# Late modulation blocks: contraction over D moved from TensorE to VectorE partial sums with a short cross-partition matmul

A Trainium2 kernel in raw Bass, reviewed for correctness before it was run.

## The reference

~~~python
import jax, jax.numpy as jnp
from jax import lax
import numpy as np
D_MODEL = 1024
BATCH = 1
SEQ = 128
DEPTH = 1
DEC_BATCH = 1
DEC_SEQ = 1024
PAST_LEN = 256
GRID_W = 64
EPS = 1e-6
HG_HEADS = 4
HG_DK = 128
HG_DV = 128
HG_KW = HG_HEADS * HG_DK
HG_VW = HG_HEADS * HG_DV
HG_CHUNK = 32
LRU_W = D_MODEL // 2
LRU_BLOCKS = 8
LRU_BW = LRU_W // LRU_BLOCKS
CONV_W = 4
LRU_C = 8.0
PK_HEADS = 8
N_KEYS = 128
N_EXPERTS = N_KEYS * N_KEYS
PK_TOPK = 16
PK_DQ = 256
PK_DH = PK_DQ // 2
PK_TOKEN_BLOCK = 128
IN_SIZES = (HG_KW, HG_KW, HG_KW, HG_VW, HG_VW, LRU_W, LRU_W, D_MODEL, D_MODEL)
IN_W = sum(IN_SIZES)
IN_SPLITS = tuple(sum(IN_SIZES[:i + 1]) for i in range(len(IN_SIZES) - 1))
kernel_name = 'hybrid_hgrn2_rglru_peer_diffusion_step'
def _rmsnorm(x, w):
    xf = x.astype(jnp.float32)
    y = xf * lax.rsqrt(jnp.mean(xf * xf, axis=-1, keepdims=True) + EPS)
    return (y * w.astype(jnp.float32)).astype(x.dtype)
def _flip(t):
    return jnp.flip(t, axis=1)
def _to_col_major(t):
    b, n, w = t.shape
    rows = n // GRID_W
    return t.reshape(b, rows, GRID_W, w).transpose(0, 2, 1, 3).reshape(b, n, w)
def _to_row_major(t):
    b, n, w = t.shape
    rows = n // GRID_W
    return t.reshape(b, GRID_W, rows, w).transpose(0, 2, 1, 3).reshape(b, n, w)
def _hgrn2_scan(q, k, v, logf, s0):
    b, n, h, _ = q.shape
    nc = n // HG_CHUNK
    def chunks(t):
        return t.astype(jnp.float32).reshape(b, nc, HG_CHUNK, h, t.shape[-1])
    q, k, v, logf = chunks(q), chunks(k), chunks(v), chunks(logf)
    cum = jnp.cumsum(logf, axis=2)
    tot = cum[:, :, -1:]
    q_dec = q * jnp.exp(cum)
    k_inv = k * jnp.exp(-cum)
    k_end = k * jnp.exp(tot - cum)
    lower = jnp.tril(jnp.ones((HG_CHUNK, HG_CHUNK), dtype=bool))
    att = jnp.where(lower, jnp.einsum('bcthk,bcshk->bchts', q_dec, k_inv), 0.0)
    o_intra = jnp.einsum('bchts,bcshv->bcthv', att, v)
    ds = jnp.einsum('bcshk,bcshv->bchkv', k_end, v)
    decay = jnp.exp(tot[:, :, 0])
    def step(s, inp):
        d, dsc = inp
        return d[..., None] * s + dsc, s
    s_fin, s_prev = lax.scan(step, s0.astype(jnp.float32),
                             (jnp.moveaxis(decay, 1, 0), jnp.moveaxis(ds, 1, 0)))
    o_inter = jnp.einsum('bcthk,bchkv->bcthv', q_dec, jnp.moveaxis(s_prev, 0, 1))
    return (o_intra + o_inter).reshape(b, n, h, -1), s_fin
def _lin_combine(left, right):
    a1, b1 = left
    a2, b2 = right
    return a1 * a2, a2 * b1 + b2
def _rglru(y, w_r, b_r, w_i, b_i, lam, h0):
    b, n, w = y.shape
    yb = y.reshape(b, n, LRU_BLOCKS, LRU_BW)
    r = jax.nn.sigmoid(jnp.einsum('bngi,gij->bngj', yb, w_r.astype(jnp.float32)).reshape(b, n, w)
                       + b_r.astype(jnp.float32))
    i = jax.nn.sigmoid(jnp.einsum('bngi,gij->bngj', yb, w_i.astype(jnp.float32)).reshape(b, n, w)
                       + b_i.astype(jnp.float32))
    log_a = -LRU_C * jax.nn.softplus(-lam.astype(jnp.float32)) * r
    a = jnp.exp(log_a)
    u = jnp.sqrt(-jnp.expm1(2.0 * log_a)) * (i * y)
    u = u.at[:, 0].add(a[:, 0] * h0.astype(jnp.float32))
    _, hs = lax.associative_scan(_lin_combine, (a, u), axis=1)
    return hs, hs[:, -1]
def _short_conv(x, w, bias):
    n = x.shape[1]
    left = CONV_W // 2
    xp = jnp.pad(x, ((0, 0), (left, CONV_W - 1 - left), (0, 0)))
    out = xp[:, 0:n] * w[0]
    for j in range(1, CONV_W):
        out = out + xp[:, j:j + n] * w[j]
    return out + bias
def _mixer(h, p, lb, hg_s0, lru_s0, col_major):
    b, n, _ = h.shape
    f32 = jnp.float32
    z = h @ p['w_in']
    q, f_fw, f_bw, v, g, xr, xg, ga, gb = jnp.split(z, IN_SPLITS, axis=-1)
    def heads(t):
        return t.astype(f32).reshape(b, n, HG_HEADS, -1)
    q = jax.nn.silu(heads(q))
    v = heads(v)
    def forget(f_raw, lb_dir):
        f = lb_dir + (1.0 - lb_dir) * jax.nn.sigmoid(f_raw.astype(f32))
        return heads(1.0 - f), heads(jnp.log(f))
    k_fw, lf_fw = forget(f_fw, lb[0])
    k_bw, lf_bw = forget(f_bw, lb[1])
    o_fw, s_fw = _hgrn2_scan(q, k_fw, v, lf_fw, hg_s0[:, 0])
    o_bw, s_bw = _hgrn2_scan(_flip(q), _flip(k_bw), _flip(v), _flip(lf_bw), hg_s0[:, 1])
    o = o_fw + _flip(o_bw)
    o = _rmsnorm(o, p['hg_norm']) * jax.nn.silu(heads(g))
    y_a = o.reshape(b, n, HG_VW).astype(h.dtype) @ p['w_branch_a']
    xr = xr.astype(f32)
    if col_major:
        xr = _to_col_major(xr)
    xc = _short_conv(xr, p['lru_conv_w'].astype(f32), p['lru_conv_b'].astype(f32))
    h_fw, e_fw = _rglru(xc, p['lru_w_r'][0], p['lru_b_r'][0], p['lru_w_i'][0], p['lru_b_i'][0],
                        p['lru_lambda'][0], lru_s0[:, 0])
    h_bw, e_bw = _rglru(_flip(xc), p['lru_w_r'][1], p['lru_b_r'][1], p['lru_w_i'][1], p['lru_b_i'][1],
                        p['lru_lambda'][1], lru_s0[:, 1])
    hr = h_fw + _flip(h_bw)
    if col_major:
        hr = _to_row_major(hr)
    y_b = (hr.astype(h.dtype) * jax.nn.gelu(xg)) @ p['w_branch_b']
    merged = jax.nn.sigmoid(ga) * y_a + jax.nn.sigmoid(gb) * y_b
    return (merged @ p['w_out'],
            jnp.stack([s_fw, s_bw], axis=1),
            jnp.stack([e_fw, e_bw], axis=1))
def _peer(h, p):
    b, n, d = h.shape
    t = b * n
    ht = h.reshape(t, d)
    qh = (ht @ p['pk_w_q']).astype(jnp.float32).reshape(t, PK_HEADS, 2, PK_DH)
    s = jnp.einsum('thpd,phkd->pthk', qh, p['pk_sub_keys'].astype(jnp.float32))
    sv, si = lax.top_k(s, PK_TOPK)
    cand = (sv[0][..., :, None] + sv[1][..., None, :]).reshape(t, PK_HEADS, PK_TOPK * PK_TOPK)
    cidx = (si[0][..., :, None] * N_KEYS + si[1][..., None, :]).reshape(t, PK_HEADS, PK_TOPK * PK_TOPK)
    best, pos = lax.top_k(cand, PK_TOPK)
    eidx = jnp.take_along_axis(cidx, pos, axis=-1)
    gate = jax.nn.softmax(best, axis=-1)
    nb = t // PK_TOKEN_BLOCK
    u_tab, v_tab = p['pk_u'], p['pk_v']
    def block(args):
        hb, eb, gb = args
        act = jax.nn.gelu(jnp.einsum('td,thkd->thk', hb, u_tab[eb]).astype(jnp.float32))
        return jnp.einsum('thk,thkd->td', (gb * act).astype(hb.dtype), v_tab[eb])
    out = lax.map(block, (ht.reshape(nb, PK_TOKEN_BLOCK, d),
                          eidx.reshape(nb, PK_TOKEN_BLOCK, PK_HEADS, PK_TOPK),
                          gate.reshape(nb, PK_TOKEN_BLOCK, PK_HEADS, PK_TOPK)))
    return out.reshape(b, n, d)
def _layer(x, cond, p, lb, hg_s0, lru_s0, col_major):
    m = (jax.nn.silu(cond.astype(jnp.float32)) @ p['w_mod'].astype(jnp.float32)
         + p['b_mod'].astype(jnp.float32))
    sh1, sc1, g1, sh2, sc2, g2 = jnp.split(m[:, None, :].astype(x.dtype), 6, axis=-1)
    h = _rmsnorm(x, p['norm1']) * (1.0 + sc1) + sh1
    mix, hg_fin, lru_fin = _mixer(h, p, lb, hg_s0, lru_s0, col_major)
    x = x + g1 * mix
    h = _rmsnorm(x, p['norm2']) * (1.0 + sc2) + sh2
    x = x + g2 * _peer(h, p)
    return x, hg_fin, lru_fin
def setup_inputs(seed: int = 0) -> dict:
    key = jax.random.key(seed)
    ks = jax.random.split(key, 32)
    D = D_MODEL
    def nrm(k, shape, s):
        return jax.random.normal(k, shape, jnp.float32) * s
    a_c = jax.random.uniform(ks[18], (DEPTH, 2, LRU_W), jnp.float32, 0.9, 0.999)
    sig = a_c ** (1.0 / LRU_C)
    lru_lambda = jnp.log(sig) - jnp.log1p(-sig)
    return {
        'x_prompt': nrm(ks[0], (BATCH, SEQ, D), 1.0),
        'x_sample': nrm(ks[1], (DEC_BATCH, DEC_SEQ, D), 1.0),
        'state_hgrn': nrm(ks[2], (DEC_BATCH, DEPTH, 2, HG_HEADS, HG_DK, HG_DV), 0.5),
        'state_rglru': nrm(ks[3], (DEC_BATCH, DEPTH, 2, LRU_W), 0.5),
        'c': nrm(ks[4], (DEC_BATCH, D), 1.0),
        'c_ctx': nrm(ks[5], (D,), 1.0),
        'w_mod': nrm(ks[6], (DEPTH, D, 6 * D), 0.5 * D ** -0.5),
        'b_mod': nrm(ks[7], (DEPTH, 6 * D), 0.01),
        'norm1': 1.0 + nrm(ks[8], (DEPTH, D), 0.02),
        'w_in': nrm(ks[9], (DEPTH, D, IN_W), D ** -0.5),
        'hg_lb_logits': nrm(ks[10], (2, DEPTH + 1, HG_KW), 0.5),
        'hg_norm': 1.0 + nrm(ks[11], (DEPTH, HG_DV), 0.02),
        'lru_conv_w': nrm(ks[12], (DEPTH, CONV_W, LRU_W), CONV_W ** -0.5),
        'lru_conv_b': nrm(ks[13], (DEPTH, LRU_W), 0.01),
        'lru_w_r': nrm(ks[14], (DEPTH, 2, LRU_BLOCKS, LRU_BW, LRU_BW), LRU_BW ** -0.5),
        'lru_b_r': nrm(ks[15], (DEPTH, 2, LRU_W), 0.01),
        'lru_w_i': nrm(ks[16], (DEPTH, 2, LRU_BLOCKS, LRU_BW, LRU_BW), LRU_BW ** -0.5),
        'lru_b_i': nrm(ks[17], (DEPTH, 2, LRU_W), 0.01),
        'lru_lambda': lru_lambda,
        'w_branch_a': nrm(ks[19], (DEPTH, HG_VW, D), HG_VW ** -0.5),
        'w_branch_b': nrm(ks[20], (DEPTH, LRU_W, D), LRU_W ** -0.5),
        'w_out': nrm(ks[21], (DEPTH, D, D), D ** -0.5),
        'norm2': 1.0 + nrm(ks[22], (DEPTH, D), 0.02),
        'pk_w_q': nrm(ks[23], (DEPTH, D, PK_HEADS * PK_DQ), D ** -0.5),
        'pk_sub_keys': nrm(ks[24], (DEPTH, 2, PK_HEADS, N_KEYS, PK_DH), PK_DH ** -0.5),
        'pk_u': nrm(ks[25], (DEPTH, N_EXPERTS, D), D ** -0.5),
        'pk_v': nrm(ks[26], (DEPTH, N_EXPERTS, D), PK_HEADS ** -0.5),
        'norm_f': 1.0 + nrm(ks[27], (D,), 0.02),
    }
def reference(x_prompt, x_sample, state_hgrn, state_rglru, c, c_ctx, w_mod, b_mod, norm1, w_in,
              hg_lb_logits, hg_norm, lru_conv_w, lru_conv_b, lru_w_r, lru_b_r, lru_w_i, lru_b_i,
              lru_lambda, w_branch_a, w_branch_b, w_out, norm2, pk_w_q, pk_sub_keys, pk_u, pk_v,
              norm_f):
    lb_all = jnp.cumsum(jax.nn.softmax(hg_lb_logits.astype(jnp.float32), axis=1), axis=1)
    xp, xs = x_prompt, x_sample
    cond_ctx = c_ctx[None, :]
    n_ctx = x_prompt.shape[0]
    hg_new, lru_new = [], []
    for l in range(DEPTH):
        p = {'w_mod': w_mod[l], 'b_mod': b_mod[l], 'norm1': norm1[l], 'w_in': w_in[l],
             'hg_norm': hg_norm[l], 'lru_conv_w': lru_conv_w[l], 'lru_conv_b': lru_conv_b[l],
             'lru_w_r': lru_w_r[l], 'lru_b_r': lru_b_r[l], 'lru_w_i': lru_w_i[l],
             'lru_b_i': lru_b_i[l], 'lru_lambda': lru_lambda[l], 'w_branch_a': w_branch_a[l],
             'w_branch_b': w_branch_b[l], 'w_out': w_out[l], 'norm2': norm2[l],
             'pk_w_q': pk_w_q[l], 'pk_sub_keys': pk_sub_keys[l], 'pk_u': pk_u[l], 'pk_v': pk_v[l]}
        lb = lb_all[:, l]
        hg0 = jnp.zeros((n_ctx, 2, HG_HEADS, HG_DK, HG_DV), jnp.float32)
        lr0 = jnp.zeros((n_ctx, 2, LRU_W), jnp.float32)
        xp, hg_fin, lru_fin = _layer(xp, cond_ctx, p, lb, hg0, lr0, False)
        hg_new.append(hg_fin)
        lru_new.append(lru_fin)
        xs, _, _ = _layer(xs, c, p, lb, state_hgrn[:, l], state_rglru[:, l], True)
    y_prompt = _rmsnorm(xp, norm_f)
    y_sample = _rmsnorm(xs, norm_f)
    new_state_hgrn = jnp.stack(hg_new, axis=1)
    new_state_rglru = jnp.stack(lru_new, axis=1)
    return (y_prompt, y_sample, new_state_hgrn, new_state_rglru)
_drawn_inputs = setup_inputs
def setup_inputs(seed=0):
    import zlib
    import numpy as np
    out = dict(_drawn_inputs(seed))
    spreads = {}
    factors = {'state_hgrn': 25.897,
     'state_rglru': 3.644,
     'norm1': 3.446,
     'hg_norm': 8.0,
     'lru_b_r': 41.112,
     'lru_b_i': 31.492,
     'norm2': 23.061,
     'norm_f': 9.453,
     'lru_conv_b': 4.316}
    for name, (base, spread) in spreads.items():
        noise = np.random.default_rng([zlib.crc32(name.encode()), seed]).standard_normal(out[name].shape)
        drawn = base * np.exp(spread * noise) if base else spread * noise
        out[name] = __import__('jax').numpy.asarray(drawn.astype(out[name].dtype))
    for name, factor in factors.items():
        out[name] = (out[name] * factor).astype(out[name].dtype)
    return out
~~~

## The kernel before

This version passed the check below.

Parts that the change does not touch are left out, as marked.

~~~python
from contextlib import ExitStack
import numpy as np
import concourse.bass as bass
from concourse import mybir
ALU = mybir.AluOpType
ACT = mybir.ActivationFunctionType
F32 = mybir.dt.float32
I32 = mybir.dt.int32
U32 = mybir.dt.uint32
AX_X = mybir.AxisListType.X
P = 128
D = 1024
KD = D // P
N_CTX = 128
N_LAT = 1024
T = N_CTX + N_LAT
TILES = T // P
NCH = 3
CH = T // NCH
GRID_W = 64
GRID_H = N_LAT // GRID_W
EPS = 1e-6
HEADS = 4
CHUNK = 32
CPT = P // CHUNK
NCK = T // CHUNK
LRU_C = 8.0
MODW = 6 * D
MODC = MODW // 512
MOD1 = 2 * D // 512
PK_HEADS = 8
TOPK = 16
NKEYS = 128
NEG = -3.0e38
RING = 8
ROUNDS = PK_HEADS * TOPK // RING
PAIRS = PK_HEADS // 2
RPP = ROUNDS // PAIRS
DVE_HEAD = 29
GATE_STEPS = 6
LRU_STEP = 11
GRP = 2
P_LB, P_CW, P_CB, P_BR, P_BI, P_LAM, P_HN, P_H0, NPAR = 0, 4, 8, 9, 11, 13, 15, 16, 18
B_FF, B_Q, B_FB, B_XR, B_V, B_GATES, B_G, B_XG, B_SSQ = 0, 1, 2, 3, 4, 5, 9, 10, 11
W_BLOCKS = (B_FF, B_Q, B_FB, B_XR, B_V, B_G, B_XG)
NB = len(W_BLOCKS)
ZC = (B_SSQ + 1) * NCH
TI = 2 * TILES
A_HT = 0
A_OA = A_HT + KD * T
A_HB = A_OA + HEADS * T
A_W = A_HB + HEADS * T
A_BUF = A_W + NB * D
XR_W = T + 8
A_S = A_BUF + 17 * T + XR_W
NS = 12
A_ATT = A_S + NS * P
A_KET = A_ATT + 4 * P
A_SM = A_KET + 2 * CPT * P
A_WRI = A_SM + T + CHUNK
A_S0 = A_WRI + 4 * P
A_SF = A_S0 + 2 * P
A_END = A_SF + 2 * P
A_MG = A_BUF
A_WM = A_W
WM = 24 * P
A_SIG = A_MG + KD * T
A_WO = A_END - KD * D
A_MOD = A_SIG + 4 * CH
assert A_MOD + KD * 512 + 4 * 512 <= A_WO
A_X = A_WM
A_WQ = 0
A_KEY = A_WQ + 16 * D
A_RING = A_W
A_B = A_RING + RING * 2 * D
assert A_KEY + 16 * P <= A_RING and A_WM + 2 * WM <= A_BUF and A_X + 6 * D <= A_BUF
assert A_B >= A_MG + KD * T and A_B + 8 * D + 64 <= A_WO
def late_chunk(c):
    return (B_G, B_XG)[c // NCH], c % NCH
def wait_alone(eng, sem, value):
    eng.wait_ge(sem, value)
    eng.nop(nofuse=True)
class Chain:
    def __init__(self, eng, sem, base=0):
        self.eng, self.sem, self.base, self.n = eng, sem, base, 0
    def __call__(self, ins, alone=False):
        self.n += 1
        ins.then_inc(self.sem, 1)
        if alone:
            wait_alone(self.eng, self.sem, self.base + self.n)
        else:
            self.eng.wait_ge(self.sem, self.base + self.n)
def build(nc, xT, x_tok, cT, w_mod, b_mod, n1T, w_in, par, wri, s0, w_mg, w_out, n2, nf, w_q, keys,
          uv, y_out, hg_out, lru_out, mod_d, x1_d):
    ctx = ExitStack()
    sb = lambda name, shape, dt=F32: nc.alloc_sbuf_tensor(name, shape, dt)
    sem = lambda name: nc.alloc_semaphore(name)
    AR = sb("arena", [P, A_END])
    ident = sb("ident", [P, P])
    ones = sb("ones", [P, P])
    zero = sb("zero", [P, P])
    mask_f = sb("mask_f", [P, P])
    mask_b = sb("mask_b", [P, P])
    cs = sb("cs", [P, KD, 2])
    n1 = sb("n1", [P, KD])
    sh1 = sb("sh1", [P, KD, 2])
    w1 = sb("w1", [P, KD, 2])
    eps = sb("eps", [P, 1])
    pr = sb("pr", [P, NPAR])
    ps_ = sb("ps_", [P, 40])
    dec = sb("dec", [P, 2, NCK])
    ef = sb("ef", [P, 2])
    PS = nc.alloc_psum_tensor("ps", [P, 8, 512], F32)
    hT = AR[:, A_HT:A_OA].rearrange("p (k t) -> p k t", k=KD)
    oA = AR[:, A_OA:A_HB].rearrange("p (k t) -> p k t", k=HEADS)
    hB = AR[:, A_HB:A_W].rearrange("p (k t) -> p k t", k=HEADS)
    W = AR[:, A_W:A_BUF].rearrange("p (b k c) -> p b k c", b=NB, k=KD)
    buf = lambda n: AR[:, A_BUF + n * T:A_BUF + (n + 1) * T]
    Q, SG, K, CUM = buf(0), [buf(1), buf(2)], [buf(3), buf(4)], buf(5)
    QD, KI, KE = [buf(6), buf(7)], [buf(8), buf(9)], [buf(10), buf(11)]
    V, XC, R, I = buf(12), buf(13), [buf(14), buf(15)], [buf(16), AR[:, A_BUF + 17 * T + 0:A_BUF + 17 * T + 0 + T]]
    XR = AR[:, A_BUF + 17 * T:A_BUF + 17 * T + XR_W]
    S = AR[:, A_S:A_ATT].rearrange("p (n v) -> p n v", n=NS)
    ATT = AR[:, A_ATT:A_KET].rearrange("p (d n t) -> p d n t", d=2, n=2)
    KET = AR[:, A_KET:A_SM].rearrange("p (n j k) -> p n j k", n=2, j=CPT)
    SM = AR[:, A_SM:A_WRI]
    WRI = AR[:, A_WRI:A_S0].rearrange("p (g c) -> p g c", g=4)
    S0 = AR[:, A_S0:A_SF].rearrange("p (d v) -> p d v", d=2)
    SF = AR[:, A_SF:A_END].rearrange("p (d v) -> p d v", d=2)
    WMOD = AR[:, A_BUF:A_BUF + MOD1 * 4096].rearrange("p (n k c) -> p n k c", n=MOD1, k=KD)
    a_mrow = A_BUF + MOD1 * 4096
    MROW, BROW = AR[0:2, a_mrow:a_mrow + 2 * D], AR[0:2, a_mrow + 2 * D:a_mrow + 4 * D]
    a_sq = A_OA
    SQ = [AR[:, a_sq + n * T:a_sq + (n + 1) * T] for n in range(2)]
    RS = AR[:, a_sq + 2 * T:a_sq + 3 * T]
    assert a_mrow + 4 * D <= A_ATT and 3 <= HEADS
    WMOD2 = AR[:, A_MOD:A_MOD + 4096].rearrange("p (k c) -> p k c", k=KD)
    MROW2 = [AR[0:2, A_MOD + 4096 + n * 512:A_MOD + 4096 + (n + 1) * 512] for n in range(2)]
    BROW2 = [AR[0:2, A_MOD + 4096 + n * 512:A_MOD + 4096 + (n + 1) * 512] for n in range(2, 4)]
    Vt = V.rearrange("p (t v) -> p t v", t=TILES)
    ROOT = [CUM, SG[1]]
    s_c, s_ms = sem("consts_ready"), sem("consts_step")
    l_x, l_c, l_b, s_silu = [sem(f"l_x{n}") for n in range(KD // 2)], sem("l_c"), sem("l_b"), sem("silu_ready")
    l_mw, l_mw2 = [sem(f"l_mw{c}") for c in range(MOD1)], sem("l_mw_late")
    m_ready, m_evac, s_dv = sem("mod_ready"), sem("mod_evac"), sem("dve_chain")
    s_act = sem("act_chain")
    t_ready, w1_ready = sem("modT_ready"), sem("w1_ready")
    sq_r, ssq_r, sd_r, h_ready = sem("square_ready"), sem("ssq_ready"), sem("sd_ready"), sem("h_ready")
    md_out = sem("mod_written")
    l_w = [sem(f"l_w{b}") for b in range(NB)]
    l_par = sem("l_par")
    z_ready, z_free = sem("z_ready"), sem("z_free")
    pa = [sem(f"par_{n}") for n in range(6)]
    f_r = [sem("f0_ready"), sem("f1_ready")]
    lf_r = [sem("lf0_ready"), sem("lf1_ready")]
    cum_r = [sem("cum0_ready"), sem("cum1_ready")]
    e_r = [sem("exp0_ready"), sem("exp1_ready")]
    tc_r = [sem("tc0_ready"), sem("tc1_ready")]
    e3_r = [sem("expend0_ready"), sem("expend1_ready")]
    k_r = [sem("kq0_ready"), sem("kq1_ready")]
    xc_r = sem("conv_ready")
    t2_r = [sem("tanh0_ready"), sem("tanh1_ready")]
    lru_done, hg_done = sem("lru_done"), sem("hg_done")
    ket_r, ket_e = sem("ket_ready"), sem("ket_evac")
    att_r, att_m = sem("att_ready"), sem("att_masked")
    ds_r, s_r = sem("ds_ready"), sem("state_ready")
    o_r, o_a = sem("o_ready"), sem("o_added")
    osq_r = sem("osq_ready")
    st_out = sem("state_out")
    def tile_of(it):
        return it if it < TILES else TI - 1 - it
    count, reads, writes = 0, {}, {}
    slot = 0
    for it in range(TI):
        d, tt = it // TILES, tile_of(it)
        first_ctx, first_lat = tt == 0, tt == (1 if d == 0 else TILES - 1)
        for jj in range(CPT):
            if jj == 0 and first_ctx:
                cur = (zero[:], None)
            elif jj == 0 and first_lat:
                cur = (S0[:, d, :], None)
            reads[it, jj] = cur
            last_lat = jj == CPT - 1 and tt == (TILES - 1 if d == 0 else 1)
            if last_lat:
                continue
            count += 1
            if jj == CPT - 1 and tt == 0:
                writes[it, jj] = (SF[:, d, :], count, True)
                cur = None
            else:
                writes[it, jj] = (S[:, slot % NS, :], count, False)
                cur = (S[:, slot % NS, :], count)
                slot += 1
    NSU = count
    LAST_CTX = max(k for _, k, final in writes.values() if final)
    state_of = lambda it, jj: reads[it, jj]
    MG = AR[:, A_MG:A_SIG].rearrange("p (k t) -> p k t", k=KD)
    WMG = [AR[:, A_WM + n * WM:A_WM + (n + 1) * WM].rearrange("p (b c) -> p b c", c=P) for n in range(2)]
    SIG = [[AR[:, A_SIG + (2 * n + g) * CH:A_SIG + (2 * n + g + 1) * CH] for g in range(2)] for n in range(2)]
    WO = AR[:, A_WO:A_WO + KD * D].rearrange("p (k c) -> p k c", k=KD)
    XT = [AR[:, A_X + n * D:A_X + (n + 1) * D] for n in range(6)]
# ... lines 202 to 206 left out
    NMG = KD * NCH
    WQ = AR[:, A_WQ:A_WQ + 16 * D].rearrange("p (k c) -> p k c", k=KD)
    KEYS = AR[:, A_KEY:A_KEY + 16 * P]
    RG = AR[:, A_RING:A_B].rearrange("p (s c) -> p s c", s=RING)
    bt = lambda n: AR[:, A_B + n * D:A_B + (n + 1) * D]
    XN, XE, H2N, H2C, H2T_, W2B, SH2B, G2B, _, NFB, QQ, DG_, Y, SC_, CD_, OH_ = [bt(n) for n in range(16)]
    assert A_B + 16 * D <= A_END
    H2T = H2T_.rearrange("p (k t) -> p k t", k=KD)
    QS, QTS = QQ[:, 0:512], QQ[:, 512:1024]
    DG = DG_.rearrange("p (s c) -> p s c", s=RING)
    SCS, SCW = SC_[:, 0:512], SC_[:, 512:1024]
    CAND, CANDW = CD_[:, 0:512], CD_[:, 512:1024]
    OH = [OH_[:, 0:512], OH_[:, 512:1024]]
    small = [A_B + 8 * D]
    def sm(*shape, dt=F32):
        n = int(np.prod(shape))
        ap = AR[:, small[0]:small[0] + n]
        small[0] += n
        assert small[0] <= A_B + 9 * D
        if dt != F32:
            ap = ap.bitcast(dt)
        names = "abc"[:len(shape)]
        return ap if len(shape) == 1 else ap.rearrange(
            f"p ({' '.join(names)}) -> p {' '.join(names)}", **{k: d for k, d in zip(names, shape)})
    st = sm(8)
    EIDX, GATE = sm(2 * P, dt=U32), sm(2 * P)
    IDXS = sm(2, RING, dt=U32)
    iota = sm(TOPK)
    SV, SI, SIF = sm(4, TOPK), sm(4, TOPK, dt=U32), sm(4, TOPK)
    BEST, POS = sm(2, TOPK), sm(2, TOPK, dt=U32)
    PRE, GEL, COEF = sm(RING), sm(RING), sm(RING)
    PHL = sb("places", [P, 2, 2, TOPK], U32)[:]
    PHF, EE = sb("places_f", [P, 2, 2, TOPK])[:], sb("key_numbers", [P, 2, 2, TOPK])[:]
# ... lines 240 to 252 left out
    PAIR_STEPS, FRONT_STEPS, END_STEPS = 16, 2, 2
    def row(ap):
        return ap.partition_broadcast(P)
    def stage_b_sp(sp):
        def mod_load(j, slot):
            sp.dma_start(WMOD2, w_mod[j + MOD1]).then_inc(l_mw2, 16)
            sp.dma_start(BROW2[slot], b_mod[:, bass.ds((j + MOD1) * 512, 512)]).then_inc(l_mw2, 16)
        def block_done(i, u, more=True):
            j = i * 2 + u
# ... lines 262 to 267 left out
            wait_alone(sp, m_evac, j + 1 + MOD1)
            sp.dma_start(mod_d[:, bass.ds((j + MOD1) * 512, 512)], MROW2[u]).then_inc(md_out, 16)
            wait_alone(sp, md_out, (j + 1) * 16)
        mod_load(0, 0)
        with sp.Fori(0, KD // 2 - 1) as i:
# ... lines 273 to 321 left out
    def stage_b_pool(pool):
        pool.wait_ge(x1_st[0], 16 * ((TILES + 1) // 2))
        pool.wait_ge(x1_st[1], 16 * (TILES // 2))
        nc.gpsimd.iota(iota, pattern=[[1, TOPK]], base=0, channel_multiplier=0,
                       allow_small_or_imprecise_dtypes=True).then_inc(it_r, 1)
        def fetch(r, par_, first=False):
            pool.wait_ge(idx_r, r + 1)
            for s in range(RING):
                if not first:
                    wait_alone(pool, v_used, r * RING + (s + 1 - RING))
                nc.gpsimd.indirect_dma_start(
                    out=RG[:, s, :], out_offset=None, in_=uv,
                    in_offset=bass.IndirectOffsetOnAxis(ap=IDXS[:, par_, s:s + 1], axis=0),
                ).then_inc(gathered[s], 16)
# ... lines 336 to 338 left out
            fetch(i * 2 + 2, 0)
            fetch(i * 2 + 3, 1)
    def stage_b_pe(pe):
        def merge(i, first=False):
            for u in range(2):
                pe.wait_ge(l_wm[u], i * 16 + 16)
                for n in range(NCH):
                    c = u * NCH + n
                    if not first or c >= 2:
                        pe.wait_ge(mg_free, i * 2 * NCH + c)
                    b = 4 * (c % 2)
                    sl = slice(n * CH, (n + 1) * CH)
                    for g, (src, w0, nk) in enumerate(((hT, 0, KD), (hT, KD, KD), (oA, 2 * KD, HEADS),
                                                       (hB, 2 * KD + HEADS, HEADS))):
                        if first and c == 0 and g == 2:
                            pe.wait_ge(hg_done, HEADS)
                            pe.wait_ge(lru_done, HEADS + 1)
                        if g == 3 and n == 0 and not (first and u == 0):
                            pe.wait_ge(m_evac, i * 2 + u + MOD1)
                        for k in range(nk):
                            mm = nc.tensor.matmul(PS[:, b + g, 0:CH], WMG[u][:, w0 + k, :], src[:, k, sl],
                                                  start=(k == 0), stop=(k == nk - 1))
                    mm.then_inc(mg_ready, 1)
                pe.wait_ge(mg_free, i * 2 * NCH + (u + 1) * NCH)
                pe.wait_ge(l_mw2, i * 64 + (u + 1) * 32)
                for k in range(KD):
                    mm = nc.tensor.matmul(PS[0:2, 4 * ((u + 1) * NCH % 2) + 3, :], cs[:, k, :], WMOD2[:, k, :],
                                          start=(k == 0), stop=(k == KD - 1))
                mm.then_inc(m_ready, 1)
        merge(0, first=True)
        with pe.Fori(1, KD // 2) as i:
            merge(i)
        pe.wait_ge(mg_free, NMG + 1)
        pe.wait_ge(m_evac, MODC)
        pe.wait_ge(l_wo, 16)
        for t in range(TILES):
            if t >= 2:
                pe.wait_ge(mix_f, t - 1)
            for n in range(2):
                for k in range(KD):
                    mm = nc.tensor.matmul(PS[:, 2 * (t % 2) + n, :], MG[:, k, t * P:(t + 1) * P],
                                          WO[:, k, n * 512:(n + 1) * 512], start=(k == 0), stop=(k == KD - 1))
            mm.then_inc(mix_r, 1)
        pe.wait_ge(mix_f, TILES - 1)
        pe.wait_ge(l_wq, 80)
        def front(tn):
            pe.wait_ge(h2_r, tn + 1)
            for k in range(KD):
                mm = nc.tensor.transpose(PS[:, 2 + k // 4, (k % 4) * P:(k % 4 + 1) * P],
                                         H2N[:, k * P:(k + 1) * P], ident[:])
            mm.then_inc(h2t_r, 1)
        def queries(tn, i, ks):
            if ks[0] == 0:
                wait_alone(pe, h2t_e, tn + 1)
            for k in ks:
                mm = nc.tensor.matmul(PS[:, 4, :], H2T[:, k, :], WQ[:, k, bass.ds(i * 512, 512)],
                                      start=(k == 0), stop=(k == KD - 1))
            if ks[-1] == KD - 1:
                mm.then_inc(q_r, 1)
        def turn(tn, i):
            pe.wait_ge(q_e, tn * PAIRS + i + 1)
            for c in range(4):
                mm = nc.tensor.transpose(PS[:, 5, c * P:(c + 1) * P], QS[:, c * P:(c + 1) * P], ident[:])
            mm.then_inc(qt_r, 1)
        def score(tn, i):
            pe.wait_ge(qt_e, tn * PAIRS + i + 1)
            for c in range(4):
                mm = nc.tensor.matmul(PS[:, 6, c * P:(c + 1) * P], QTS[:, c * P:(c + 1) * P],
                                      KEYS[:, bass.ds(i * 512 + c * P, P)], start=True, stop=True)
            mm.then_inc(sc_r, 1)
        def pair(tn, i):
            queries(tn, i, range(KD))
# ... lines 411 to 420 left out
        def rounds(t, i, between):
            for q in range(RPP):
                for s in range(RING):
                    n0 = (t * ROUNDS + i * RPP + q) * RING + s + 1
                    pe.wait_ge(diag_r, n0)
                    for n in range(2):
                        mm = nc.tensor.matmul(PS[:, n, :], DG[:, s, :], RG[:, s, D + n * 512:D + (n + 1) * 512],
                                              start=False, stop=False, skip_group_check=True)
                    mm.then_inc(v_used, 1)
                    at = (q * RING + s + 1) / GRP - 1
                    if at in between:
                        between[at]()
        def clear():
            for n in range(2):
                nc.tensor.matmul(PS[:, n, :], zero[:], zero[:, 0:1].to_broadcast([P, 512]),
                                 start=True, stop=False, skip_group_check=True)
        def tile(t, last=False):
            pe.wait_ge(acc_free, t)
            clear()
            rounds(t, 0, {} if last else {1: lambda: front(t + 1)} | pair_between(t + 1, 0))
            with pe.Fori(1, PAIRS) as i:
                rounds(t, i, {} if last else pair_between(t + 1, i))
        front(0)
        for i in range(2):
# ... lines 445 to 454 left out
    def stage_b_act(act):
        A = nc.scalar.activation
# ... lines 457 to 508 left out
            A(st[:, 3:4], st[:, 2:3], ACT.Sqrt, bias=eps[:], scale=1.0 / D).then_inc(e_sd, 1)
        def front_between(tn):
            return {0: lambda: row_norm(tn), 2: lambda: rows_out(tn)} | pair_between(tn, 0)
        def tile(t, last=False):
            rounds(t, 0, {3: lambda: end(t - 1)} | ({} if last else front_between(t + 1)))
            with act.Fori(1, PAIRS) as i:
                rounds(t, i, {} if last else pair_between(t + 1, i))
        row_norm(0)
        rows_out(0)
        for i in range(2):
            queries_out(0, i)
            turned_out(0, i)
            scores_out(0, i)
            gates(0, i)
        rounds(0, 0, two_pairs_between(0, 2))
        rounds(0, 1, front_between(1))
        rounds(0, 2, pair_between(1, 1))
        rounds(0, 3, two_pairs_between(1, 2))
        with act.Fori(1, TILES - 1) as t:
            tile(t)
        tile(TILES - 1, last=True)
        end(TILES - 1)
    def stage_b_dve(dve):
        v = nc.vector
        dve.wait_ge(hg_done, HEADS)
        v.memset(mask_f[:, 0:1], 0.0).then_inc(mg_free, 1)
        with dve.Fori(0, KD // 2) as i:
            for u in range(2):
                for n in range(NCH):
                    c = u * NCH + n
                    dve.wait_ge(mg_sig, i * 2 * NCH + c + 1)
                    for g in range(2):
                        ins = v.tensor_tensor(SIG[c % 2][g], PS[:, 4 * (c % 2) + 2 + g, 0:CH], SIG[c % 2][g],
                                              ALU.mult)
                    ins.then_inc(mg_ch, 1)
                    dve.wait_ge(mg_ch, i * 2 * NCH + c + 1)
                    v.tensor_tensor(MG[:, i * 2 + u, n * CH:(n + 1) * CH], SIG[c % 2][0], SIG[c % 2][1],
                                    ALU.add).then_inc(mg_free, 1)
                dve.wait_ge(m_ready, i * 2 + u + 1 + MOD1)
                v.tensor_tensor(MROW2[u], PS[0:2, 4 * ((u + 1) * NCH % 2) + 3, :], BROW2[u],
                                ALU.add).then_inc(m_evac, 1)
        def front(tn, rows):
            ch = Chain(dve, c_front, tn * FRONT_STEPS)
            dve.wait_ge(n_sd, tn + 1)
            rows()
            ch(v.reciprocal(st[:, 4:5], st[:, 1:2]))
            ch(v.scalar_tensor_tensor(out=H2N, in0=XN, scalar=st[:, 4:5], in1=W2B, op0=ALU.mult, op1=ALU.mult))
            v.tensor_tensor(H2N, H2N, SH2B, ALU.add).then_inc(h2_r, 1)
            assert ch.n == FRONT_STEPS
        class Top16:
            lo, hi = slice(0, 8), slice(8, 16)
            def __init__(self, ch, n, vals, idx, src, work):
                self.ch, self.n, self.vals, self.idx, self.src, self.work = ch, n, vals, idx, src, work
            def best8(self):
                for c in range(self.n):
                    ins = v.max(self.vals(c, self.lo), self.src(c))
                self.ch(ins, alone=True)
            def places8(self):
                for c in range(self.n):
                    v.match_replace(self.work(c), self.vals(c, self.lo), self.src(c), NEG)
                    ins = v.max_index(self.idx(c, self.lo), self.vals(c, self.lo), self.src(c))
                self.ch(ins, alone=True)
            def next8(self):
# ... lines 572 to 581 left out
        class Pair:
# ... lines 583 to 603 left out
            def places(self):
                ch = self.ch
                v.tensor_copy(EE[:, 0, :, 0:1], BEST[:, :, 0:1])
                v.tensor_scalar(PHL[:, 0], POS, 4, None, ALU.logical_shift_right)
                ch(v.tensor_scalar(PHL[:, 1], POS, TOPK - 1, None, ALU.bitwise_and))
                v.tensor_tensor(BEST, BEST, EE[:, 0, :, 0:1].to_broadcast([P, 2, TOPK]),
                                ALU.subtract).then_inc(top_r, 1)
# ... lines 611 to 619 left out
            def experts(self):
# ... lines 621 to 632 left out
                dve.wait_ge(pair_done, self.m + 1)
                assert ch.n == PAIR_STEPS, ch.n
            def between(self):
                return {6: self.keys_best, 7: self.keys.places8, 8: self.keys.next8, 9: self.candidates,
# ... lines 637 to 659 left out
        def rounds(t, i, between, last=False):
            todo = None
            for q in range(RPP):
                for g in range(RING // GRP):
                    for s in range(g * GRP, (g + 1) * GRP):
# ... lines 665 to 667 left out
                        if todo:
                            coef(t, i, *todo)
                            todo = None
                    ins.then_inc(dots, 1)
                    todo = (q, g)
# ... lines 673 to 683 left out
        class End:
# ... lines 685 to 696 left out
            def norm(self):
                dve.wait_ge(e_sd, self.t + 1)
                self.ch(v.reciprocal(st[:, 7:8], st[:, 3:4]))
                v.scalar_tensor_tensor(out=Y, in0=Y, scalar=st[:, 7:8], in1=NFB, op0=ALU.mult,
                                       op1=ALU.mult).then_inc(y_r, 1)
                assert self.ch.n == END_STEPS, self.ch.n
        def front_between(tn):
            return {1: lambda: front(tn, lambda: dve.wait_ge(l_rows2, 32))} | Pair(tn, 0).between()
# ... lines 705 to 710 left out
        def tile(t, last=False):
            end = End(t - 1)
            between = {0: end.read_sum, 2: end.residual, 4: end.norm}
            rounds(t, 0, between if last else between | front_between(t + 1))
            with dve.Fori(1, PAIRS - last) as i:
                rounds(t, i, {} if last else Pair(t + 1, i).between())
            dve.wait_ge(y_st, t * 16)
            dve.wait_ge(l_g2, 32)
            if last:
                rounds(t, PAIRS - 1, {}, last=True)
            else:
                next_tile(t)
        def first_rows():
# ... lines 724 to 765 left out
    def _(sp):
        sp.dma_start(cs[:], cT).then_inc(l_c, 16)
        sp.dma_start(n1[:], n1T).then_inc(l_c, 16)
        for k in range(0, KD, 2):
# ... lines 770 to 800 left out
        for n in range(2):
            sp.dma_start(WMG[n], w_mg[n]).then_inc(l_wm[n], 16)
        results(HEADS - 1)
        sp.wait_ge(st_out, 48 * HEADS)
        sp.dma_start(WO, w_out).then_inc(l_wo, 16)
        stage_b_sp(sp)
    @block.gpsimd
    def _(pool):
        ch = Chain(pool, s_ms)
        ch(nc.gpsimd.memset(ones[:], 1.0))
        keep = dict(fill=0.0)
        ch(nc.gpsimd.affine_select(out=mask_f[:], in_=ones[:], compare_op=ALU.is_ge, fill=0.0, base=0,
                                   pattern=[[1, P]], channel_multiplier=-1))
        ch(nc.gpsimd.affine_select(out=mask_b[:], in_=ones[:], compare_op=ALU.is_ge, fill=0.0, base=0,
                                   pattern=[[-1, P]], channel_multiplier=1))
        ch(nc.gpsimd.affine_select(out=ident[:], in_=mask_f[:], compare_op=ALU.is_ge, fill=0.0, base=0,
                                   pattern=[[-1, P]], channel_multiplier=1))
        for m in (mask_f, mask_b):
            v = m[:].rearrange("p (c t) -> p c t", c=CPT)
            ch(nc.gpsimd.affine_select(out=v, in_=v, compare_op=ALU.is_ge, fill=0.0, base=0,
                                       pattern=[[-CHUNK, CPT], [0, CHUNK]], channel_multiplier=1))
            ch(nc.gpsimd.affine_select(out=v, in_=v, compare_op=ALU.is_ge, fill=0.0, base=CHUNK - 1,
                                       pattern=[[CHUNK, CPT], [0, CHUNK]], channel_multiplier=-1))
        nc.gpsimd.memset(zero[:], 0.0)
        nc.gpsimd.memset(eps[:], EPS).then_inc(s_c, 1)
        ch(nc.gpsimd.memset(AR[:, A_ATT:A_SM], 0.0))
        ch(nc.gpsimd.memset(AR[:, A_SM:A_WRI], 1.0))
        ch(nc.gpsimd.memset(SM.rearrange("p (n c) -> p n c", c=CHUNK)[:, :, 0:1], 0.0))
        nc.gpsimd.memset(AR[:, A_WRI:A_S0], 0.0).then_inc(s_c, 1)
        stage_b_pool(pool)
    @block.tensor
    def _(pe):
        pe.wait_ge(s_silu, 1)
        pe.wait_ge(s_c, 1)
        for k in range(KD):
            pe.wait_ge(sq_r, k + 1)
            for n in range(NCH):
                mm = nc.tensor.matmul(PS[:, 3 + n, 0:CH], ones[:], SQ[k % 2][:, n * CH:(n + 1) * CH],
                                      start=(k == 0), stop=(k == KD - 1))
            mm.then_inc(ssq_r, 1)
        for c in range(MOD1):
            pe.wait_ge(l_mw[c], 16)
            if c >= 2:
                pe.wait_ge(m_evac, c - 1)
            for k in range(KD):
                mm = nc.tensor.matmul(PS[0:2, c % 2, :], cs[:, k, :], WMOD[:, c, k, :],
                                      start=(k == 0), stop=(k == KD - 1))
            mm.then_inc(m_ready, 1)
        pe.wait_ge(m_evac, MOD1)
        for n in range(2 * KD):
            mm = nc.tensor.transpose(PS[:, 2, 2 * n:2 * n + 2], MROW[:, n * P:(n + 1) * P], ident[0:2, 0:2])
        mm.then_inc(t_ready, 1)
        with pe.Fori(0, HEADS) as h:
            def z_bank(b, n):
# ... lines 855 to 857 left out
                return PS[:, n, 0:CH]
            def project(b, n, ks=range(KD)):
                if ks[0] == 0:
                    pe.wait_ge(l_w[W_BLOCKS.index(b)], h * 16 + 16)
                    z_bank(b, n)
                z = PS[:, n, 0:CH]
                w = W[:, W_BLOCKS.index(b)]
                if b == B_V:
                    for u in range(CH // P):
                        t = n * (CH // P) + u
                        for k in ks:
                            mm = nc.tensor.matmul(z[:, u * P:(u + 1) * P], hT[:, k, t * P:(t + 1) * P],
                                                  w[:, k, :], start=(k == 0), stop=(k == KD - 1))
                else:
                    for k in ks:
                        if b == B_FF and n == 0:
                            pe.wait_ge(h_ready, k + 1)
                        mm = nc.tensor.matmul(z, w[:, k, :], hT[:, k, n * CH:(n + 1) * CH],
                                              start=(k == 0), stop=(k == KD - 1))
                if ks[-1] == KD - 1:
                    mm.then_inc(z_ready, 1)
            for b in (B_FF, B_Q, B_FB, B_XR, B_V):
                for n in range(NCH):
                    project(b, n)
            def lru_gate(c):
# ... lines 883 to 886 left out
                z = z_bank(B_GATES + g, n)
                nc.tensor.matmul(z, WRI[:, g, :], XC[:, n * CH:(n + 1) * CH],
                                 start=True, stop=True).then_inc(z_ready, 1)
            def fill(it):
                if it < GATE_STEPS:
                    for c in range(2):
                        lru_gate(2 * it + c)
                else:
                    c, part = divmod(it - GATE_STEPS, 2)
                    project(*late_chunk(c), range(part * KD // 2, (part + 1) * KD // 2))
            def scores(it):
# ... lines 898 to 900 left out
                sl = slice(tt * P, (tt + 1) * P)
                nc.tensor.transpose(PS[:, 3, 0:P], KE[d][:, sl], ident[:]).then_inc(ket_r, 1)
                if it:
                    pe.wait_ge(att_m, h * TI + it)
                nc.tensor.matmul(PS[:, 4, 0:P], KI[d][:, sl], QD[d][:, sl],
                                 start=True, stop=True).then_inc(att_r, 1)
            def shares(it):
                pe.wait_ge(ket_e, h * TI + it + 1)
                for j in range(CPT):
                    mm = nc.tensor.matmul(PS[:, 5 + it % 2, j * P:(j + 1) * P], KET[:, it % 2, j, :],
                                          Vt[:, tile_of(it), :], start=True, stop=True)
                mm.then_inc(ds_r, 1)
            def outputs(it):
                d, tt = it // TILES, tile_of(it)
                pe.wait_ge(att_m, h * TI + it + 1)
                if it:
                    pe.wait_ge(o_a, h * TI + it)
                nc.tensor.matmul(PS[:, 7, 0:P], Vt[:, tt, :], ATT[:, d, it % 2, :], start=True, stop=False)
                for jj in range(CPT):
                    j = jj if d == 0 else CPT - 1 - jj
                    st, cnt = state_of(it, jj)
                    if cnt is not None:
                        pe.wait_ge(s_r, h * NSU + cnt)
                    c = slice(tt * P + j * CHUNK, tt * P + (j + 1) * CHUNK)
                    mm = nc.tensor.matmul(PS[:, 7, j * CHUNK:(j + 1) * CHUNK], st, QD[d][:, c],
                                          start=False, stop=(jj == CPT - 1))
                mm.then_inc(o_r, 1)
            pe.wait_ge(z_free, h * ZC + (B_V + 1) * NCH)
            scores(0)
# ... lines 930 to 937 left out
            for n in range(NCH):
                pe.wait_ge(osq_r, h * NCH + n + 1)
                z = z_bank(B_SSQ, n)
                nc.tensor.matmul(z, ones[:], K[1][:, n * CH:(n + 1) * CH], start=True, stop=True)\
                    .then_inc(z_ready, 1)
            pe.wait_ge(z_free, (h + 1) * ZC)
        stage_b_pe(pe)
    @block.scalar
    def _(act):
        A = nc.scalar.activation
        act.wait_ge(l_c, 32)
        A(cs[:], cs[:], ACT.Silu).then_inc(s_silu, 1)
        for k in range(KD):
            if k % 2 == 0:
# ... lines 952 to 962 left out
        with act.Fori(0, HEADS) as h:
            def evac(b, n, out, func, in_=None, **kw):
                act.wait_ge(z_ready, h * ZC + b * NCH + n + 1)
                return A(out, PS[:, n, 0:CH] if in_ is None else in_, func, **kw)
            def block_out(b, out, func, **kw):
                for n in range(NCH):
# ... lines 969 to 980 left out
            def exps(d):
                act.wait_ge(cum_r[d], h + 1)
                A(QD[d], CUM, ACT.Exp)
                A(KI[d], CUM, ACT.Exp, scale=-1.0)
                e = CHUNK - 1 if d == 0 else 0
                ends = CUM.rearrange("p (c t) -> p c t", t=CHUNK)[:, :, e]
                A(dec[:, d, :], ends, ACT.Exp).then_inc(e_r[d], 1)
# ... lines 988 to 995 left out
            for n in range(NCH):
                lo = N_CTX if n == 0 else 0
                rows = (CH - lo) // GRID_W
                src = PS[:, n, lo:CH].rearrange("p (r c) -> p r c", c=GRID_W)
# ... lines 1000 to 1045 left out
    def _(dve):
# ... lines 1047 to 1057 left out
        v.tensor_copy(sh1[:], mt[:, 0])
        ch(v.tensor_scalar(w1[:], mt[:, 1], 1.0, None, ALU.add))
        ch(v.tensor_tensor(w1[:], w1[:], n1[:].unsqueeze(2).to_broadcast([P, KD, 2]), ALU.mult))
        for k in range(KD):
# ... lines 1062 to 1066 left out
            for s, sl in enumerate((slice(0, N_CTX), slice(N_CTX, T))):
                ins = v.tensor_scalar(hT[:, k, sl], hT[:, k, sl], sh1[:, k, s:s + 1], None, ALU.add)
            ins.then_inc(h_ready, 1)
        base = ch.n
# ... lines 1071 to 1073 left out
        with dve.Fori(0, HEADS) as h:
# ... lines 1075 to 1084 left out
            ex = ps_[:, 8:12].rearrange("p (d l) -> p d l", d=2)
            v.tensor_scalar(ps_[:, 18:20], ps_[:, 16:18], 1.0, None, ALU.add).then_inc(pa[2], 1)
            ch(v.tensor_tensor(ps_[:, 2:4], ex[:, :, 0], ex[:, :, 1], ALU.add))
            ch(v.reciprocal(ps_[:, 2:4], ps_[:, 2:4]))
            ch(v.tensor_tensor(ps_[:, 24:26], ex[:, :, 0], ps_[:, 2:4], ALU.mult))
            v.tensor_scalar(ps_[:, 26:28], ps_[:, 24:26], -1.0, 1.0, ALU.mult, ALU.add)
            ch(v.tensor_scalar(ps_[:, 22:24], ps_[:, 18:20], -1.0, None, ALU.add))
            ch(v.tensor_scalar(ps_[:, 28:30], ps_[:, 22:24], 0.0, None, ALU.is_equal))
            ch(v.tensor_tensor(ps_[:, 22:24], ps_[:, 22:24], ps_[:, 28:30], ALU.add))
# ... lines 1094 to 1100 left out
            v.tensor_scalar(ps_[:, 34:36], ps_[:, 20:22], LRU_C / 2, None, ALU.mult)
            v.tensor_scalar(ps_[:, 36:38], ps_[:, 20:22], -LRU_C, None, ALU.mult).then_inc(pa[4], 1)
            def forget(d):
                dve.wait_ge(z_free, h * ZC + NCH * ((B_FF, B_FB)[d] + 1))
# ... lines 1105 to 1172 left out
            O, OS = K[0], K[1]
# ... lines 1174 to 1260 left out
_OUTS = {"y_out": (TILES, P, D), "hg_out": (2, HEADS, P, P), "lru_out": (HEADS, P, 2)}
def make(nc, shapes):
    args = [nc.dram_tensor(f"in_{n}", s, F32, kind="ExternalInput").ap() for n, s in shapes.items()]
    args += [nc.dram_tensor(f"out_{n}", s, F32, kind="ExternalOutput").ap() for n, s in _OUTS.items()]
    args.append(nc.dram_tensor("mod_scratch", (2, MODW), F32).ap())
    args.append(nc.dram_tensor("x1_scratch", (TILES, P, D), F32).ap())
# ... lines 1267 to 1279 left out
~~~

## The change

The eight late blocks of the modulation vector were each computed by eight fp32 matmuls of `cs[:, k, :]` against `WMOD2[:, k, :]` on TensorE, in the middle of the merge loop. The change lets VectorE form `sum_k cs[p,k,c] * WMOD2[p,k,:]` for both condition rows in the gaps after the first two merge chunks of each block. TensorE then only sums over partitions, with two matmuls whose stationary operand `pick[:, c, :]` holds ones in column c. Row 0 accumulates in a new 512-column buffer and row 1 accumulates in place in `WMOD2[:, 0]`, so little extra SBUF is needed.

~~~diff
--- before.py
+++ after.py
@@ -66,9 +66,9 @@
 WM = 24 * P
 A_SIG = A_MG + KD * T
 A_WO = A_END - KD * D
 A_MOD = A_SIG + 4 * CH
-assert A_MOD + KD * 512 + 4 * 512 <= A_WO
+assert A_MOD + KD * 512 + 5 * 512 <= A_WO
 A_X = A_WM
 A_WQ = 0
 A_KEY = A_WQ + 16 * D
 A_RING = A_W
@@ -105,8 +105,9 @@
     n1 = sb("n1", [P, KD])
     sh1 = sb("sh1", [P, KD, 2])
     w1 = sb("w1", [P, KD, 2])
     eps = sb("eps", [P, 1])
+    pick = sb("pick", [P, 2, 2])
     pr = sb("pr", [P, NPAR])
     ps_ = sb("ps_", [P, 40])
     dec = sb("dec", [P, 2, NCK])
     ef = sb("ef", [P, 2])
@@ -135,8 +136,9 @@
     RS = AR[:, a_sq + 2 * T:a_sq + 3 * T]
     assert a_mrow + 4 * D <= A_ATT and 3 <= HEADS
     WMOD2 = AR[:, A_MOD:A_MOD + 4096].rearrange("p (k c) -> p k c", k=KD)
     MROW2 = [AR[0:2, A_MOD + 4096 + n * 512:A_MOD + 4096 + (n + 1) * 512] for n in range(2)]
+    MACC = [AR[:, A_MOD + 4096 + 4 * 512:A_MOD + 4096 + 5 * 512], WMOD2[:, 0]]
     BROW2 = [AR[0:2, A_MOD + 4096 + n * 512:A_MOD + 4096 + (n + 1) * 512] for n in range(2, 4)]
     Vt = V.rearrange("p (t v) -> p t v", t=TILES)
     ROOT = [CUM, SG[1]]
     s_c, s_ms = sem("consts_ready"), sem("consts_step")
@@ -145,9 +147,9 @@
     m_ready, m_evac, s_dv = sem("mod_ready"), sem("mod_evac"), sem("dve_chain")
     s_act = sem("act_chain")
     t_ready, w1_ready = sem("modT_ready"), sem("w1_ready")
     sq_r, ssq_r, sd_r, h_ready = sem("square_ready"), sem("ssq_ready"), sem("sd_ready"), sem("h_ready")
-    md_out = sem("mod_written")
+    md_out, m_sum, m_first = sem("mod_written"), sem("mod_block_summed"), sem("mod_first_read")
     l_w = [sem(f"l_w{b}") for b in range(NB)]
     l_par = sem("l_par")
     z_ready, z_free = sem("z_ready"), sem("z_free")
     pa = [sem(f"par_{n}") for n in range(6)]
@@ -359,12 +361,12 @@
                             mm = nc.tensor.matmul(PS[:, b + g, 0:CH], WMG[u][:, w0 + k, :], src[:, k, sl],
                                                   start=(k == 0), stop=(k == nk - 1))
                     mm.then_inc(mg_ready, 1)
                 pe.wait_ge(mg_free, i * 2 * NCH + (u + 1) * NCH)
-                pe.wait_ge(l_mw2, i * 64 + (u + 1) * 32)
-                for k in range(KD):
-                    mm = nc.tensor.matmul(PS[0:2, 4 * ((u + 1) * NCH % 2) + 3, :], cs[:, k, :], WMOD2[:, k, :],
-                                          start=(k == 0), stop=(k == KD - 1))
+                pe.wait_ge(m_sum, (i * 2 + u + 1) * KD)
+                for c in range(2):
+                    mm = nc.tensor.matmul(PS[0:2, 4 * ((u + 1) * NCH % 2) + 3, :], pick[:, c, :], MACC[c],
+                                          start=(c == 0), stop=(c == 1))
                 mm.then_inc(m_ready, 1)
         merge(0, first=True)
         with pe.Fori(1, KD // 2) as i:
             merge(i)
@@ -529,8 +531,24 @@
         tile(TILES - 1, last=True)
         end(TILES - 1)
     def stage_b_dve(dve):
         v = nc.vector
+        def mod_sums(j, ks):
+            if ks[0] == 0:
+                dve.wait_ge(l_mw2, j * 32 + 32)
+            for k in ks:
+                if k:
+                    dve.wait_ge(m_sum, j * KD + k)
+                for c in range(2):
+                    if k == 0:
+                        ins = v.tensor_scalar(MACC[c], WMOD2[:, 0], cs[:, 0, c:c + 1], None, ALU.mult)
+                        if c == 0:
+                            ins.then_inc(m_first, 1)
+                            dve.wait_ge(m_first, j + 1)
+                    else:
+                        ins = v.scalar_tensor_tensor(out=MACC[c], in0=WMOD2[:, k], scalar=cs[:, k, c:c + 1],
+                                                     in1=MACC[c], op0=ALU.mult, op1=ALU.add)
+                ins.then_inc(m_sum, 1)
         dve.wait_ge(hg_done, HEADS)
         v.memset(mask_f[:, 0:1], 0.0).then_inc(mg_free, 1)
         with dve.Fori(0, KD // 2) as i:
             for u in range(2):
@@ -543,8 +561,10 @@
                     ins.then_inc(mg_ch, 1)
                     dve.wait_ge(mg_ch, i * 2 * NCH + c + 1)
                     v.tensor_tensor(MG[:, i * 2 + u, n * CH:(n + 1) * CH], SIG[c % 2][0], SIG[c % 2][1],
                                     ALU.add).then_inc(mg_free, 1)
+                    if n < 2:
+                        mod_sums(i * 2 + u, range(n * KD // 2, (n + 1) * KD // 2))
                 dve.wait_ge(m_ready, i * 2 + u + 1 + MOD1)
                 v.tensor_tensor(MROW2[u], PS[0:2, 4 * ((u + 1) * NCH % 2) + 3, :], BROW2[u],
                                 ALU.add).then_inc(m_evac, 1)
         def front(tn, rows):
@@ -821,8 +841,11 @@
                                        pattern=[[-CHUNK, CPT], [0, CHUNK]], channel_multiplier=1))
             ch(nc.gpsimd.affine_select(out=v, in_=v, compare_op=ALU.is_ge, fill=0.0, base=CHUNK - 1,
                                        pattern=[[CHUNK, CPT], [0, CHUNK]], channel_multiplier=-1))
         nc.gpsimd.memset(zero[:], 0.0)
+        ch(nc.gpsimd.memset(pick[:], 0.0))
+        for c in range(2):
+            nc.gpsimd.memset(pick[:, c, c:c + 1], 1.0)
         nc.gpsimd.memset(eps[:], EPS).then_inc(s_c, 1)
         ch(nc.gpsimd.memset(AR[:, A_ATT:A_SM], 0.0))
         ch(nc.gpsimd.memset(AR[:, A_SM:A_WRI], 1.0))
         ch(nc.gpsimd.memset(SM.rearrange("p (n c) -> p n c", c=CHUNK)[:, :, 0:1], 0.0))
~~~

## The check

The check is the build for the chip, then a run in the instruction-level simulator with its race detector on. The run must end, and the outputs must be finite and agree with the reference within bounds. The ways it can end:

A. it passes
B. a data race: two accesses to the same memory (SBUF, PSUM or DRAM) that nothing orders, a PSUM bank conflict among them
C. a semaphore race: a wait that different increments can meet, or an increment or clear that is not ordered with a wait and can change what the wait sees
D. deadlock or hang: instructions wait on each other for ever, whether the build finds the cycle, the simulator stops, or the run times out
E. NaN or inf turns up in an output or on the way
F. wrong values: finite, but they differ from the reference by more than the check allows
G. a read of memory that was never written or still holds another tile's data, or an access out of bounds
H. the build refuses the kernel: no space, an operand or instruction that the hardware rules do not allow, or a check of the builder such as low-precision accumulation
I. the chip stops the program with an error

## The review, before the run

**Space taken by `MACC[0]`.** With the constants worked out, `A_MOD` = 36352 and `MACC[0]` spans 42496 to 43008. `A_WO` = 43432, so the new assert holds.
- In the head loop this range was the end of `R[0]` and the start of `R[1]`. These are LRU gate buffers that no visible matmul reads. VectorE consumes what ScalarE derives from them, and `dve.wait_ge(hg_done, HEADS)` stands before the first write.
- Later the range is the second half of `G2B` (41984 to 43008). That row also covers `BROW2[1]`, so its load already had to follow the last `m_evac`. That increment follows `dve.wait_ge(m_ready, ...)`, hence TensorE's last read of `MACC`.
- `st` starts at 43008 and is not touched.
- The arena is 206,496 bytes per partition. The visible small tensors bring it to about 210.6 KB against roughly 213 KB usable, so the 16 bytes of `pick` fit.

**`WMOD2` reuse (single buffer).** VectorE is now its reader and also writes slice 0.
- Per block the order is: load, `dve.wait_ge(l_mw2, j * 32 + 32)`, sums, `m_sum`, `pe.wait_ge(m_sum, (i * 2 + u + 1) * KD)`, matmul, `m_ready`.
- SP's condition for the next `mod_load` is in omitted lines. It had to follow TensorE's old read of `WMOD2`, so it rests on `m_ready` or something later. TensorE now reaches that point only after all VectorE reads, so the old guard still covers them.
- This is the place that deserves the least trust, because the guarding line is not shown.

**In-place row 1.** `MACC[1]` is `WMOD2[:, 0]`, so row 0 must read that slice before row 1 overwrites it. `dve.wait_ge(m_first, j + 1)` separates the two. From k = 1 on, slice 0 is used only as the accumulator.

**Counts.**
- `m_first` gets one increment per block and the wait is j+1.
- `m_sum` gets KD = 8 per block. Step k waits for 8j+k, which is the value after step k−1. TensorE waits for 8(j+1), and the final value is 64.
- Each `m_sum` increment sits on the second op of its step. In-order completion covers the first op, the same pattern as the `SIG` pair with `mg_ch`.
- `l_mw2` rises by 32 per block. Block j+1's increments cannot start before block j's wait has passed.

**Rewriting `MACC[0]`.** The next block's first write follows VectorE's own wait on `m_ready` for the previous block.

**Deadlock.** VectorE may now stall on `l_mw2` after chunk n = 0. Load j+1 is issued in SP's handling of block j, which needs only events of block j. VectorE has produced or waited for those before it enters block j+1. TensorE waits for `m_sum` only after it has issued all three chunks. VectorE finishes the sums after n = 1, before it needs chunk n = 2 or `m_ready`. No cycle appears. Block 0 is loaded without any stage-B VectorE work.

**PSUM.** The outputs remain in bank 7 (u = 0) and bank 3 (u = 1). The `mg_free` and `m_evac` guards are unchanged, and the two matmuls form one start/stop group.

**`pick`.** The zero fill is waited on through `ch`, then two disjoint columns are set to one. The `eps` memset that follows carries `s_c`, and TensorE waits for `s_c` at its start. `zero` already relies on a later increment in the same way. `Chain` renumbers its own later steps.

**Values.** `pick[:, c, :]` sends the partition sum of `MACC[c]` to row c and adds zero to the other row. The ops give `(WMOD2_k * cs) + MACC`. `cs` is a separate tensor, and VectorE is ordered after the Silu through earlier `m_ready` waits. Everything is fp32; only the summation order changes.

**Operand rules.** All operands start at partition 0, the shapes are [P,512] with [P,1] scalars, and the call forms match existing uses. Register-valued waits in front of `scalar_tensor_tensor` already occur in `front`.

Chances: A 90%, B 3%, C 1%, D 2%, E 0.5%, F 1%, G 1%, H 1%, I 0.5%.

Forecast: A.

## The result

The version passed the check.

## Which parts matter

Each of these was run through the same check:

- the change without its part at lines 363 to 366 (from `pe.wait_ge(l_mw2, i * 64 + (u + 1) * 32)`) of the kernel before: failed with a data race ("RaceCondition: Single-core race (core 0) / READ(arena) without proper synchronization with prior op WRITE(arena) which is DVE instruction #744, but this READ is only synchronized with DVE instructions through #740. / Prior Instruction I-5662 : DVE TensorScalarPtr out=[dt.float32@arena_set+36352:[[51624, 128], [1, 512]]] in=[dt.float32@arena_set+38912:[[51624, 128], [1, 512]], dt.float32@cs_set+11:[[16, 128], [1, 1]], dt.float32@arena_set+36352:[[51624, 128], [1, 512]]] op0=AluOpType.mult reverse0=False op1=AluOpType.add reverse1=False apply_transpose=Fal")

## Why

**The part with the wait on `m_sum` is what a run decides.** With lines 363 to 366 as before, TensorE again waits on `l_mw2` and reads `WMOD2`. That run failed with a race on the arena.
- The unordered write is at offset 36352, which is `WMOD2[:, 0]` and so `MACC[1]`. Its first input is at 38912 = 36352 + 5·512 and its scalar is `cs` element 11 = 5·2 + 1. It is therefore the k = 5, c = 1 step.
- `mg_free` does not cover this step, because the memset on `mask_f` gives one increment before the loop. TensorE's wait for `i * 2 * NCH + (u + 1) * NCH` is thus met by the add of chunk n = 1. VectorE issues steps k = 4 to 7 after that add.
- The tool's numbers fit. If #740 is that add, k = 4 takes #741 and #742, and k = 5, c = 1 is #744.
- In the passing version, `pe.wait_ge(m_sum, (i * 2 + u + 1) * KD)` needs all eight increments of the block. A threshold lower by one would leave the k = 7 pair unordered (not run).

**The early `mg_free` is enough for PSUM.** At u = 0 the short matmul writes bank 7, last used by chunk c = 1, whose add is the one waited for. At u = 1 it writes bank 3, last used by c = 4, and five adds of the trip have then finished. Before the bank's next g = 3 matmul stands `pe.wait_ge(m_evac, i * 2 + u + MOD1)`.

**The in-place row.** Both rows need the original `WMOD2[:, 0]`, and row 1 overwrites it. Row 0 reads first, and `dve.wait_ge(m_first, j + 1)` holds row 1 back. With c in the other order and a wait between the two, row 0 would be built on an already scaled slice and come out wrong (not run). Whether the detector would object to the same order without the `m_first` wait was not run either.

**The accumulator chain.** Step k reads what step k−1 wrote. `dve.wait_ge(m_sum, j * KD + k)` asks for exactly the count after step k−1. The Vector engine page of the Trainium skill says the drain between two Vector instructions does not make a read after write safe, so the drain cannot stand in for these waits. The same page reports that one Vector instruction in between removed the stale read in its measurements, and here the other row's instruction stands between two steps of a row, so whether a chip would go wrong without the waits is open.

**Reuse of the buffers.** VectorE rewrites `MACC[0]` only after its own wait on `m_ready` for the previous block, and that increment sits on TensorE's last read. The SP line that guards the next load of `WMOD2` is among the lines left out. The full run passed with the race detector on, which agrees with a sufficient guard there but does not name it.

**Space.** `MACC[0]` ends at 36352 + 4096 + 2560 = 43008, and `A_WO` = 51624 − 8192 = 43432. The tool text confirms both 36352 and the row width 51624. Only 424 columns are left, so a second separate 512-column accumulator would trip the corresponding assert. Reusing slice 0 avoids that.

**The partition sum.** `pick[:, c, :]` has ones in column c and zeros in the other. The two matmuls form one start/stop group and leave one sum in each row. The zero fill is waited on through `ch`, and the `eps` memset that raises `s_c` comes after the two columns of ones.

**Not settled.** The run restored the old wait and the old operands together, so it does not separate them. No run removed `m_first`, the `m_sum` waits on VectorE, or the `ch` on the `pick` fill.

## On a chip

The pass leaves the speed of the change on a chip open: nothing shown times the VectorE sums against the fp32 matmuls they replace. By the SBUF page of the Trainium skill, a VectorE instruction with two SBUF inputs contends with a GpSimd instruction that reads SBUF. That bears on time, and nothing shown suggests it changes values.

## The review in hindsight

The forecast was right. The deciding step was tying TensorE's read to the full count of the block: "TensorE waits for 8(j+1)". The run with the old wait restored confirms that the order between VectorE's sums and TensorE's read depends on that part.

There is one gap. For PSUM the review names the banks, but of the guards it says just "The `mg_free` and `m_evac` guards are unchanged", without working out the count. The memset on `mask_f` puts `mg_free` one ahead, so the wait before the short matmul passes after chunk n = 1 and not after n = 2. That count shows two things. The bank written is already free at that point, and `mg_free` gives no cover for steps k = 4 to 7. The second makes the `m_sum` wait indispensable, which the review never says. The lines needed for the count were all visible, and the conclusion does not change.

The review gave least trust to the guard on reloading `WMOD2`, whose line is not shown. The pass agrees with its argument that the old guard still covers the new readers.

## What to carry to other kernels

When one engine takes over the production of another engine's operands, check that the consumer waits on a semaphore raised by the last new write or by a later compute instruction of the same engine. A wait left over from the old work may pass earlier than it seems: here an increment before the loop lets `mg_free` pass before half of the sums are issued, and the run without the new wait raced. Work out each threshold with real numbers, including increments made before the loop. Where a partial sum is carried from one Vector instruction to the next, look for a semaphore wait or an explicit drain at each step, because the automatic drain between them does not make the read safe.
